# A change to a kernel

A Trainium2 kernel in raw Bass for eight cores. Each change is traced through the code before it is run; then its result is given, and at the end why.

## The inputs

From the reference program:

~~~python
D_MODEL = 1024
BATCH = 8
SEQ = 2048
DEPTH = 2
DEC_BATCH = 128
DEC_SEQ = 8
PAST_LEN = 16384
D_MIX = D_MODEL
D_A = D_MIX // 2
A_HEADS = 8
A_HEAD_DIM = D_A // A_HEADS
CHUNK = 128
D_B = D_MIX // 4
CONV_B = 31
D_C = D_MIX - D_A - D_B
CONV_C = 3
D_IN = 2 * D_A + 2 * D_B + 3 * D_C
D_FF = 4 * D_MODEL
EPS = 1e-6
def setup_inputs(seed: int = 0) -> dict:
    key = jax.random.key(seed)
    ks = jax.random.split(key, 24)
    nrm = lambda k, shp, sc: jax.random.normal(k, shp, jnp.float32) * sc
    return {
        "x_prompt": nrm(ks[0], (BATCH, SEQ, D_MODEL), 1.0),
        "x_sample": nrm(ks[1], (DEC_BATCH, DEC_SEQ, D_MODEL), 1.0),
        "state_conv_b": nrm(ks[2], (DEPTH, DEC_BATCH, CONV_B - 1, D_B), 0.5),
        "state_conv_c": nrm(ks[3], (DEPTH, DEC_BATCH, CONV_C - 1, D_C), 0.5),
        "norm1_g": 1.0 + nrm(ks[4], (DEPTH, D_MODEL), 0.02),
        "w_in": nrm(ks[5], (DEPTH, D_MODEL, D_IN), D_MODEL ** -0.5),
        "a_ln_g": 1.0 + nrm(ks[6], (DEPTH, D_A), 0.02),
        "a_ln_b": nrm(ks[7], (DEPTH, D_A), 0.02),
        "a_ws": nrm(ks[8], (DEPTH, A_HEADS, CHUNK, CHUNK), CHUNK ** -0.5),
        "a_bias": 1.0 + nrm(ks[9], (DEPTH, A_HEADS, CHUNK), 0.02),
        "b_conv_w": nrm(ks[10], (DEPTH, CONV_B, D_B), CONV_B ** -0.5),
        "b_conv_b": nrm(ks[11], (DEPTH, D_B), 0.02),
        "b_ln_g": 1.0 + nrm(ks[12], (DEPTH, D_B), 0.02),
        "b_ln_b": nrm(ks[13], (DEPTH, D_B), 0.02),
        "c_conv_w": nrm(ks[14], (DEPTH, CONV_C, D_C), CONV_C ** -0.5),
        "w_out": nrm(ks[15], (DEPTH, D_MIX, D_MODEL), D_MIX ** -0.5),
        "norm2_g": 1.0 + nrm(ks[16], (DEPTH, D_MODEL), 0.02),
        "w_ff1": nrm(ks[17], (DEPTH, D_MODEL, D_FF), D_MODEL ** -0.5),
        "w_ff2": nrm(ks[18], (DEPTH, D_FF, D_MODEL), D_FF ** -0.5),
        "norm_f_g": 1.0 + nrm(ks[19], (D_MODEL,), 0.02),
    }
~~~

## The kernel

This version passes the check below. Parts that the changes do not touch are left out, as marked.

~~~python
import numpy as np
from contextlib import ExitStack
import concourse.bass as bass
import concourse.mybir as mybir
from concourse.bass_utils import run_bass_kernel_spmd
F32 = mybir.dt.float32
BF16 = mybir.dt.bfloat16
AF = mybir.ActivationFunctionType
ALU = mybir.AluOpType
D = 1024
DA = 512
DB = 256
# ... lines 13 to 23 left out
PIECES = [(0, 0, 2), (0, 2, 4), (0, 6, 6), (0, 12, 5), (1, 0, 6), (1, 6, 6), (1, 12, 5)]
# ... lines 25 to 27 left out
NTF = [p[2] for p in PIECES]
NBLK = 4
POS = ["A3", "A4", "N2", "A5", "A6", "A7", "A8", "A9", "B", "N1", "A1", "A2", "K", "C1", "C2", "D"]
WEIGHT = [2, 2, 2, 2, 2, 2, 2, 2, 2, 2, 2, 2, 4, 4, 3, 2]
WINDOW = [((1, "A6"), (3, "A8")), ((3, "A9"), (6, "A8")), ((6, "A9"), (9, "A8")), ((9, "A9"), (12, "A8")), ((12, "A9"), (15, "A8")),
          ((15, "A9"), (18, "N2"))]
WCOL = [(1280, 256), (1024, 256), (1792, 256), (2048, 256), (512, 512), (0, 512), (1536, 256)]
def ly(m):
    return m // 9
def isamp(m):
    return m % 9 == 8
def nt(m):
    return 1 if isamp(m) else 2
# ... lines 41 to 47 left out
    return 0 if m == 0 else 2 * m - 1
def qn2(m):
    return 2 * m + 2 if m < NM - 1 else 2 * NM - 1
NSEQ = [nt(0)] + [n for m in range(NM) for n in ([nt(m + 1)] if m + 1 < NM else []) + [nt(m)]]
def NC(q):
# ... lines 53 to 61 stand in the diff
    return sum(2 * NBLK * NTF[i] for i in range(k))
def unit1(k, b, i):
    ng = len(groups1(k))
    if b == 0:
        j, uh = i // 8, i // 4 % 2
# ... lines 67 to 76 left out
def slotuse(t, k):
    return sum(1 for i in range(k + 1) if t < NTF[i])
# ... lines 79 to 82 left out
def piece_of(l, t):
    for k in range(NK):
        if FLY[k] == l and FT0[k] <= t < FT0[k] + NTF[k]:
# ... lines 86 to 88 left out
def last_group(k):
    return group_of(FLY[k], FT0[k] + NTF[k] - 1)
# ... lines 91 to 95 left out
def early_tiles(k, j):
    t0, n = groups1(k)[j]
    cut = tile0(last_group(k)) - FT0[k]
    return t0, min(t0 + n, cut) - t0
# ... lines 100 to 103 left out
def f1_late(m):
    return any(u[0] < ending(m) and u[2] == 1 for u in units_at(m + 1, "N2"))
def kept(m):
    return sum(1 for i in range(m + 1) if ending(i) is None)
def finals(k, t):
    return sum(NTF[i] for i in range(k) if FLY[i] == L - 1) + t
def stage_units(k):
    u = []
    for b in range(NBLK):
        u += [(k, b, 1, i) for i in range(n1u(k))]
        u += [(k, b, 2, i) for i in range(2 * NTF[k])]
# ... lines 115 to 122 left out
        units = stage_units(k)
# ... lines 124 to 132 left out
def units_at(m, pos):
    return PLACE.get(m * len(POS) + POS.index(pos), [])
class Sems:
    pass
def build_nc():
# ... lines 138 to 145 left out
    norm1_g = din("norm1_g", [L, D])
    w_in = din("w_in", [L, D, DIN])
# ... lines 148 to 156 left out
    w_out = din("w_out", [L, D, D])
    norm2_g = din("norm2_g", [L, D])
    w_ff1 = din("w_ff1", [L, D, DFF])
    w_ff2 = din("w_ff2", [L, DFF, D])
    norm_f_g = din("norm_f_g", [D])
    y_o = dout("y", [T, D])
# ... lines 163 to 167 left out
    xm = [nc.dram_tensor("xm%d" % i, [T, D], F32).ap() for i in range(L)]
    xf = nc.dram_tensor("xf", [T, D], F32).ap()
    hd = [nc.dram_tensor("hd%d" % i, [17, 128, D], BF16).ap() for i in range(L)]
# ... lines 171 to 173 left out
    with ExitStack() as es:
# ... lines 175 to 179 left out
        Wout = sb("Wout", [128, 8, D], BF16)
        W = [sb("W%d" % i, [128, 8, 512], BF16) for i in range(4)]
        XF = sb("XF", [128, 6, D], F32)
        h2T = sb("h2T", [128, 6, 8, 128], BF16)
        aT = sb("aT", [128, 8, 768], BF16)
        XM = [sb("XM%d" % i, [128, 2, D], F32) for i in range(2)]
        xn = sb("xn", [128, 2, D], BF16)
        gb = [sb("gb%d" % i, [128, D], F32) for i in range(2)]
        hT = sb("hT", [128, 8, 256], BF16)
        uv = sb("uv", [128, 2, D], BF16)
        cat = sb("cat", [128, 8, 256], BF16)
        gv = sb("gv", [128, 2, DA], F32)
        G = sb("G", [128, 2, 286], F32)
        CX = sb("CX", [128, 2, 258], F32)
# ... lines 194 to 199 left out
        ident = sb("ident", [128, 128], F32)
# ... lines 201 to 204 left out
        gfb = sb("gfb", [128, D], F32)
        rlt = sb("rlt", [128, 3 * 384], BF16)
# ... lines 207 to 209 left out
        mhalf = sb("mhalf", [128, 2], F32)
        tab = sb("tab", [128, 1], F32)
        nst = sb("nst", [128, 2, 3, 2], F32)
        vst = sb("vst", [128, 2, 10], F32)
# ... lines 214 to 220 stand in the diff
        psb = [p[:].bitcast(BF16) for p in ps]
        uT = uv[:, 0, :].rearrange("p (c t) -> p c t", c=4)
        vn = uv[:, 1, :].rearrange("p (t c) -> p t c", t=2)
        h2s = uv[:].rearrange("p t (c n) -> p t c n", c=8)
# ... lines 225 to 256 left out
        def bank_sp(m, i):
            return (2 if m == 0 else 5) + i
        def bank_c1(m):
            return 0 if m == 0 else 7
        def bank_c2(m):
# ... lines 262 to 267 stand in the diff
            return ap.rearrange("p (q t) -> p q t", q=NQ)
        S = Sems()
        S.cst = sem("cst")
        S.wm = [sem("wm0"), sem("wm1")]
        S.bias = [sem("bias0"), sem("bias1")]
        S.win = [sem("win%d" % i) for i in range(7)]
        S.wout = sem("wout")
        S.w = [sem("w%d" % i) for i in range(4)]
        S.xml = [sem("xml0"), sem("xml1")]
        S.lnl = sem("lnl")
        S.hst = sem("hst")
        S.gfl = sem("gfl")
        S.h2l = [sem("h2l0"), sem("h2l1")]
        S.gb = [sem("gb0"), sem("gb1")]
        S.xfl = [sem("xfl%d" % i) for i in range(6)]
        S.setl = sem("setl")
        S.xms = [sem("xms0"), sem("xms1")]
        S.hds = sem("hds")
        S.xfs = [sem("xfs%d" % i) for i in range(6)]
        S.spill = sem("spill")
        S.sto = sem("sto")
        S.stp = sem("stp")
        S.ovs = sem("ovs")
        S.consts = sem("consts")
        S.selm = sem("selm")
        S.tril = sem("tril")
        S.p_cst = sem("p_cst")
        S.d_cst = sem("d_cst")
        S.p_ws = sem("p_ws")
        S.a_ws = sem("a_ws")
        S.p_sel = sem("p_sel")
        S.a_sel = sem("a_sel")
        S.p_bd = sem("p_bd")
        S.d_bd = sem("d_bd")
        S.p_rs = sem("p_rs")
        S.d_bb = sem("d_bb")
        S.p_hl = sem("p_hl")
        S.a_hl = sem("a_hl")
        S.a_sq = sem("a_sq")
        S.o_ne = sem("o_ne")
        S.o_rs = sem("o_rs")
        S.d_xn = sem("d_xn")
        S.p_nt = sem("p_nt")
        S.a_nv = sem("a_nv")
        S.p_c = sem("p_c")
        S.p_g = sem("p_g")
        S.p_x = sem("p_x")
        S.p_a = sem("p_a")
        S.p_v = sem("p_v")
        S.p_u = sem("p_u")
        S.p_b = sem("p_b")
        S.p_sp = sem("p_sp")
        S.a_tcp = sem("a_tcp")
        S.a_th = sem("a_th")
        S.a_gv = sem("a_gv")
        S.a_u = sem("a_u")
        S.d_cxh = sem("d_cxh")
        S.d_cx = sem("d_cx")
        S.d_gh = sem("d_gh")
        S.d_g = sem("d_g")
        S.d_cc = sem("d_cc")
        S.d_yc = sem("d_yc")
        S.d_vs = sem("d_vs")
        S.o_vr = sem("o_vr")
        S.d_vn = sem("d_vn")
        S.d_vo = sem("d_vo")
        S.d_mix = sem("d_mix")
        S.d_ya = sem("d_ya")
        S.d_tap = sem("d_tap")
        S.p_ct = sem("p_ct")
        S.d_ys = sem("d_ys")
        S.o_yr = sem("o_yr")
        S.d_yt = sem("d_yt")
        S.p_yb = sem("p_yb")
        S.a_yb = sem("a_yb")
        S.p_wo = sem("p_wo")
        S.d_wo = sem("d_wo")
        S.a_sc = sem("a_sc")
        S.p_st = sem("p_st")
        S.a_st = sem("a_st")
        S.p_sp8 = sem("p_sp8")
        S.a_sp8 = sem("a_sp8")
        S.p_f1 = sem("p_f1")
        S.a_rl = sem("a_rl")
        S.a_f = sem("a_f")
        S.p_f2 = sem("p_f2")
        S.d_x = sem("d_x")
        S.a_zs = sem("a_zs")
        S.o_ze = sem("o_ze")
        S.o_zr = sem("o_zr")
        S.d_y = sem("d_y")
        NHL = 5
        NSS = 5
# ... lines 361 to 368 left out
        def sync_engine(sp):
            def load_x(m):
# ... lines 371 to 376 left out
                if m == 10:
                    sp.wait_ge(S.d_vo, 3)
                t0, n = tile0(m), nt(m)
# ... lines 380 to 388 left out
                if isamp(m):
                    sp.dma_start(out=XM[s][:, 1, 0:512], in_=a_ln_g[ly(m):ly(m) + 1, :].partition_broadcast(128)).then_inc(S.lnl, 16)
                    sp.dma_start(out=XM[s][:, 1, 512:1024], in_=a_ln_b[ly(m):ly(m) + 1, :].partition_broadcast(128)).then_inc(S.lnl, 16)
# ... lines 392 to 402 left out
            def store_x(m):
                s, t0, n = m % 2, tile0(m), nt(m)
# ... lines 405 to 407 left out
            def store_h(m):
                t0, n = tile0(m), nt(m)
# ... lines 410 to 412 left out
            def load_h2(k, j):
                t0, n = early_tiles(k, j)
                if n <= 0:
                    return
                sp.wait_ge(S.p_f1, b1(k))
                sp.wait_ge(S.hds, 16 * kept(group_of(FLY[k], FT0[k] + t0 + n - 1)))
                sp.dma_start(out=h2T[:, t0:t0 + n, :, :].rearrange("p t c n -> p t (c n)"),
                             in_=hd[FLY[k]][FT0[k] + t0:FT0[k] + t0 + n].rearrange("t p f -> p t f")).then_inc(S.h2l[j], 16)
# ... lines 421 to 433 left out
            def store_tile(k, t):
                r = (FT0[k] + t) * 128
                if FLY[k] < L - 1:
                    sp.wait_ge(S.d_x, b2(k) + 7 * NTF[k] + t + 1)
# ... lines 438 to 441 left out
            def units(us):
                for (k, b, kind, i) in us:
                    if kind == 1 and b == NBLK - 1 and i == n1u(k) - 1 and k + 1 < NK:
                        for j in range(len(groups1(k + 1))):
                            load_h2(k + 1, j)
                    if kind == 2 and b == NBLK - 1 and i >= NTF[k]:
                        store_tile(k, i - NTF[k])
                        if i == 2 * NTF[k] - 1 and k + 1 < NK:
                            load_xf(k + 1)
# ... lines 451 to 464 left out
            def store_prompt_states(l):
                sp.wait_ge(S.a_sp8, 2 * l + 1)
                sp.dma_start(out=ncbp_o[l, :, :], in_=xnf[0:30, 0:256]).then_inc(S.stp, 16)
                sp.wait_ge(S.a_sp8, 2 * l + 2)
                sp.dma_start(out=nccp_o[l, :, :], in_=xnf[0:2, 256:512]).then_inc(S.stp, 16)
            def store_states(l):
                n = NSS * l
# ... lines 472 to 498 left out
            for m in range(NM):
# ... lines 500 to 505 left out
                if m > 0:
                    if m + 1 < NM:
                        load_x(m + 1)
                    second_norm(m - 1)
# ... lines 510 to 522 stand in the diff
                if m == 8:
                    reload()
                if isamp(m):
                    store_prompt_states(ly(m))
                for pos in ("K", "C1", "C2"):
                    units(units_at(m, pos))
                if m > 0:
                    store_x(m)
                if isamp(m):
                    store_states(ly(m))
                units(units_at(m, "D"))
# ... lines 534 to 536 left out
            units(units_at(NM, "N2"))
# ... lines 538 to 540 left out
            sp.wait_ge(S.sto, 16 * NSS * L)
            sp.wait_ge(S.stp, 16 * 2 * L)
            sp.wait_ge(S.ovs, 16 * L)
        def tensor_engine(pe):
# ... lines 545 to 552 left out
            def a1(m):
                pe.wait_ge(S.win[0], 32 * (ly(m) + 1))
# ... lines 555 to 561 left out
            def a2(m):
                pe.wait_ge(S.win[1], 32 * (ly(m) + 1))
# ... lines 564 to 569 left out
            def a3(m):
                pe.wait_ge(S.win[2], 32 * (ly(m) + 1))
# ... lines 572 to 578 left out
            def a4(m):
                pe.wait_ge(S.win[3], 32 * (ly(m) + 1))
# ... lines 581 to 583 left out
            def av(m, tt):
                if tt == 0:
                    pe.wait_ge(S.win[4], 32 * (ly(m) + 1))
# ... lines 587 to 593 left out
            def au(m, j):
                if j == 0:
                    pe.wait_ge(S.win[5], 32 * (ly(m) + 1))
# ... lines 597 to 602 left out
            def a9(m):
                pe.wait_ge(S.win[6], 32 * (ly(m) + 1))
# ... lines 605 to 607 left out
            def spatial(m):
# ... lines 609 to 615 left out
                R = BD if isamp(m) else wsT
# ... lines 617 to 643 left out
            def n2(m):
# ... lines 645 to 650 left out
                if isamp(m):
                    pe.wait_ge(S.a_st, NSS * (ly(m) + 1))
                norm_t(qn2(m), NB2)
            def hist(m):
# ... lines 655 to 661 left out
                for c in range(2):
                    ins = pe.transpose(ps[4][:, c * 128:c * 128 + r], hst[0:r, c * 128:(c + 1) * 128], ident[0:r, 0:r])
                ins.then_inc(S.p_hl, 1)
            def prompt_states(m):
                l = ly(m)
                if m + 1 < NM:
                    pe.wait_ge(S.a_nv, NC(qn1(m + 1) + 1))
                pe.wait_ge(S.d_yc, m + 1)
# ... lines 670 to 678 stand in the diff
                if m == 0:
                    pe.wait_ge(S.d_bb, 8)
                elif m + 1 < NM:
                    pe.wait_ge(S.a_nv, NC(qn1(m + 1) + 1))
                else:
                    pe.wait_ge(S.a_u, 2 * NM)
                for tt in range(nt(m)):
                    for c in range(2):
                        ins = pe.transpose(ps[bank_c1(m)][:, tt * 256 + c * 128:tt * 256 + (c + 1) * 128], acc[:, c, tt * 128:(tt + 1) * 128], ident[:])
                    ins.then_inc(S.p_ct, 1)
            def c2(m):
# ... lines 690 to 695 left out
                if isamp(m):
                    pe.wait_ge(S.a_sp8, 2 * (ly(m) + 1))
                for c in range(2):
                    for tt in range(nt(m)):
                        ins = pe.transpose(ps[bank_c2(m)][:, c * n + tt * 128:c * n + (tt + 1) * 128], yt[:, tt, c * 128:(c + 1) * 128], ident[:])
                    ins.then_inc(S.p_yb, 1)
            def wo(m):
                pe.wait_ge(S.wout, 64 * (ly(m) + 1))
# ... lines 704 to 716 left out
            def states(m):
                n = NSS * ly(m)
                pe.wait_ge(S.a_sc, 4 * (ly(m) + 1))
# ... lines 720 to 722 left out
                for s4 in range(4):
                    if s4 >= 2:
                        pe.wait_ge(S.a_st, n + s4 - 1)
                    for c in range(2):
                        ins = pe.transpose(ps[6 + s4 % 2][0:120, c * 128:(c + 1) * 128], [tcp, th][c][:, s4 * 120:(s4 + 1) * 120], ident[:])
                    ins.then_inc(S.p_st, 1)
                pe.wait_ge(S.a_st, n + 3)
                for c in range(2):
                    ins = pe.transpose(ps[6][0:32, c * 128:(c + 1) * 128], [tcp, th][c][:, 480:512], ident[:])
                ins.then_inc(S.p_st, 1)
            def setup(l):
# ... lines 734 to 738 left out
                for hg in range(2):
                    for j in range(4):
                        ins = pe.transpose(ps[2 + hg][:, j * 128:(j + 1) * 128], Wm[l][:, hg * 4 + j, :], ident[:])
# ... lines 742 to 762 left out
            def f1(k, b, i):
                u = b1(k) + b * n1u(k) + i
                uh, j, hc = unit1(k, b, i)
                t0, n_t = groups1(k)[j]
# ... lines 767 to 773 left out
                if u >= 2:
                    pe.wait_ge(S.a_rl, u - 1)
# ... lines 776 to 782 left out
            def f2(k, b, i):
                u = b2(k) + b * 2 * NTF[k] + i
                half, t = i // NTF[k], i % NTF[k]
                if t == 0:
                    pe.wait_ge(S.w[2 + half], 32 * (k * NBLK + b + 1))
                pe.wait_ge(S.a_f, b1(k) + b * n1u(k) + squares_for(k, b, t))
# ... lines 789 to 792 left out
                for c in range(8):
                    ins = pe.matmul(ps[2 + u % 2][:], lhsT=aT[:, c, t * 128:(t + 1) * 128], rhs=W[2 + half][:, c, :], start=(c == 0),
                                    stop=(c == 7))
                ins.then_inc(S.p_f2, 1)
            def units(us):
                for (k, b, kind, i) in us:
                    if kind == 1:
                        f1(k, b, i)
                    else:
                        f2(k, b, i)
# ... lines 803 to 805 left out
            pe.transpose(ps[0][:, 0:128], cstA, ident[:]).then_inc(S.p_cst, 1)
            pe.transpose(ps[1][:, 0:NCST], cstB[0:NCST, :], ident[0:NCST, 0:NCST]).then_inc(S.p_cst, 1)
# ... lines 808 to 810 left out
            for m in range(NM):
# ... lines 812 to 821 left out
                units(units_at(m, "N2"))
                av(m, 0)
                units(units_at(m, "A5"))
                if nt(m) == 2:
                    av(m, 1)
                units(units_at(m, "A6"))
                au(m, 0)
                units(units_at(m, "A7"))
                au(m, 1)
                units(units_at(m, "A8"))
                a9(m)
                units(units_at(m, "A9"))
                spatial(m)
                units(units_at(m, "B"))
                if m + 1 < NM:
                    n1(m + 1)
                units(units_at(m, "N1"))
                if m + 1 < NM:
                    a1(m + 1)
                units(units_at(m, "A1"))
                if m + 1 < NM:
                    a2(m + 1)
                units(units_at(m, "A2"))
                hist(m)
                if isamp(m):
                    prompt_states(m)
                units(units_at(m, "K"))
                c1(m)
                units(units_at(m, "C1"))
# ... lines 851 to 859 stand in the diff
            units(units_at(NM, "N2"))
            units(stage_units(NK - 1))
        def scalar_engine(act):
            def norm_sq(m, q):
                if q > 0:
                    act.wait_ge(S.p_nt, NC(q))
                for tt in range(nt(m)):
                    if q == qn2(m):
                        act.wait_ge(S.d_wo, 2 * TI(m) + 2 * tt + 2)
                    ins = act.activation(out=xn[:, tt, :], in_=xmix(m, tt) if q == qn2(m) else XM[m % 2][:, tt, :], func=AF.Square, scale=1.0 / 32.0,
# ... lines 870 to 874 left out
            def n1v(m):
                if m > 0:
                    act.wait_ge(S.p_b, m)
                for tt in range(nt(m)):
                    act.wait_ge(S.p_nt, NC(qn1(m)) + tt + 1)
                    act.activation(out=hT[:, :, tt * 128:(tt + 1) * 128], in_=psb[[7, 4][tt]].rearrange("p (c n) -> p c n", c=8),
                                   func=AF.Copy).then_inc(S.a_nv, 1)
            def n2s(m):
                if isamp(m):
                    act.wait_ge(S.stp, 32 * (ly(m) + 1))
                norm_sq(m, qn2(m))
            def n2v(m):
# ... lines 887 to 890 left out
                elif k > 0:
                    act.wait_ge(S.p_f1, b1(k))
                for tt in range(nt(m)):
                    act.wait_ge(S.p_nt, NC(qn2(m)) + tt + 1)
                    dst = h2s[:, tt, :, :] if k is None else h2T[:, tile0(m) - FT0[k] + tt, :, :]
                    act.activation(out=dst, in_=psb[6 + tt].rearrange("p (c n) -> p c n", c=8), func=AF.Copy
# ... lines 897 to 903 left out
            def a3(m):
# ... lines 905 to 909 left out
                if m == 9:
                    act.wait_ge(S.p_st, NSS)
                act.activation(out=tcp[:, :n], in_=ps[4][:, :n], func=AF.Copy).then_inc(S.a_tcp, 1)
            def av(m, tt):
# ... lines 914 to 918 left out
                act.activation(out=gv[:, tt, :], in_=ps[4 + tt][:], func=AF.Gelu_apprx_tanh).then_inc(S.a_gv, 1)
# ... lines 920 to 926 left out
            def hist(m):
# ... lines 928 to 931 left out
                for c in range(2):
                    if i < 4:
                        act.activation(out=GS[:, c, i * 4:(i + 1) * 4, 0:30],
                                       in_=ps[4][:, c * 128:c * 128 + 120].rearrange("p (q t) -> p q t", q=4), func=AF.Copy,
                                       scale=2.0).then_inc(S.a_hl, 1)
                    else:
                        act.activation(out=CXS[:, c, :, 0:2], in_=q3(ps[4][:, c * 128:c * 128 + 32]), func=AF.Copy).then_inc(S.a_hl, 1)
            def c2(m):
# ... lines 940 to 942 left out
                if m == 9:
                    act.wait_ge(S.sto, 16 * NSS)
                act.activation(out=tab[:], in_=mhalf[:, 0:1], func=AF.Silu)
                act.wait_ge(S.p_yb, 2 * m + 2)
                for c in range(2):
                    act.activation(out=cat[:, 4 + c, :n], in_=ps[bank_c2(m)][:, c * n:(c + 1) * n], func=AF.Silu, scale=blg(ly(m), c),
                                   bias=blb(ly(m), c)).then_inc(S.a_yb, 1)
# ... lines 950 to 961 stand in the diff
                act.wait_ge(S.p_wo, 2 * TI(m + 1))
# ... lines 963 to 968 stand in the diff
                                   ).then_inc(S.a_st, 1)
                act.wait_ge(S.p_st, n + 5)
                act.activation(out=hst[0:32, :], in_=ps[6][0:32, 0:256], func=AF.Copy).then_inc(S.a_st, 1)
            def setup(l):
                for hg in range(2):
                    act.wait_ge(S.p_ws, 2 * l + hg + 1)
                    act.activation(out=WSL[l][:, hg * 4:(hg + 1) * 4, :], in_=ps[2 + hg][:].rearrange("p (c t) -> p c t", c=4),
                                   func=AF.Copy).then_inc(S.a_ws, 1)
                for hg in range(2):
                    act.wait_ge(S.p_sel, 2 * l + hg + 1)
                    if l > 0:
                        act.wait_ge(S.p_bd, 2 * l)
                    act.activation(out=tmx[hg], in_=ps[hg][0:8, :], func=AF.Copy).then_inc(S.a_sel, 1)
            def f1(k, b, i):
                u = b1(k) + b * n1u(k) + i
# ... lines 984 to 993 stand in the diff
                    square(k, b, i)
            def square(k, b, i):
                u = b1(k) + b * n1u(k) + i
                uh, j, hc = unit1(k, b, i)
                t0, n_t = groups1(k)[j]
                if uh == 0 and hc == 0 and k + b > 0:
# ... lines 1000 to 1006 stand in the diff
                act.wait_ge(S.a_f, b1(k + 1))
                if z >= 1:
                    act.wait_ge(S.a_zs, z)
                if z >= 2:
                    act.wait_ge(S.o_zr, z - 1)
                act.activation(out=junk[:], in_=XF[:, t, :], func=AF.Square, scale=1.0 / 32.0, accum_out=fst[:, z % 2, 0:1]
                               ).then_inc(S.a_zs, 1)
            def units(us):
                for (k, b, kind, i) in us:
                    if kind == 1:
                        f1(k, b, i)
                    elif FLY[k] == L - 1 and b == NBLK - 1 and i >= NTF[k]:
                        final_sq(k, i - NTF[k])
# ... lines 1020 to 1022 left out
            for m in range(NM):
# ... lines 1024 to 1033 left out
                units(units_at(m, "N2"))
# ... lines 1035 to 1037 left out
                units(units_at(m, "A5"))
                if nt(m) == 2:
                    av(m, 1)
                units(units_at(m, "A6"))
                au(m, 0)
                units(units_at(m, "A7"))
# ... lines 1044 to 1046 left out
                units(units_at(m, "A8"))
                units(units_at(m, "A9"))
                units(units_at(m, "B"))
                if m + 1 < NM:
                    n1v(m + 1)
                units(units_at(m, "N1"))
                if m + 1 < NM:
                    a2(m + 1)
                units(units_at(m, "A1"))
                units(units_at(m, "A2"))
                hist(m)
                if isamp(m):
                    prompt_states(m)
                units(units_at(m, "K"))
                units(units_at(m, "C1"))
                c2(m)
                units(units_at(m, "C2"))
# ... lines 1064 to 1069 stand in the diff
            n2v(NM - 1)
            units(units_at(NM, "N2"))
            units(stage_units(NK - 1))
        def vector_engine(dve):
            taps = [0]
            def tap(m):
                l = ly(m)
# ... lines 1077 to 1079 left out
                if isamp(m):
# ... lines 1081 to 1083 left out
                if i == 0:
                    dve.wait_ge(S.d_g, m + 1)
                    if isamp(m):
# ... lines 1087 to 1091 left out
                if k == 0:
                    ins = dve.tensor_scalar(out=dst, in0=src, scalar1=bcw(l, 0, c), scalar2=bcb(l, c), op0=ALU.mult, op1=ALU.add)
                else:
                    dve.wait_ge(S.d_tap, taps[0] - 1)
                    ins = dve.scalar_tensor_tensor(out=dst, in0=src, scalar=bcw(l, k, c), in1=dst, op0=ALU.mult, op1=ALU.add)
# ... lines 1097 to 1101 left out
            def norm_x(m, q, i):
                dve.wait_ge(S.o_rs, q + 1)
                dve.wait_ge(S.gb[i], 16 * (ly(m) + 1))
                for tt in range(nt(m)):
                    dve.scalar_tensor_tensor(out=xn[:, tt, :], in0=xmix(m, tt) if i == 1 else XM[m % 2][:, tt, :], scalar=nst[:, q % 2, 2, tt:tt + 1], in1=gb[i][:],
                                             op0=ALU.mult, op1=ALU.mult).then_inc(S.d_xn, 1)
            def cx(m):
                n = 128 * nt(m)
                if isamp(m):
                    pass
                elif m % 9 == 0:
                    dve.memset(CX[:, :, 0:2], 0.0).then_inc(S.d_cxh, 1)
                else:
                    dve.wait_ge(S.d_cx, m)
                    dve.tensor_copy(out=CX[:, :, 0:2], in_=CX[:, :, 256:258]).then_inc(S.d_cxh, 1)
                dve.wait_ge(S.p_x, m + 1)
                dve.wait_ge(S.a_tcp, m + 1)
                if isamp(m):
                    for c in range(2):
                        ins = dve.tensor_tensor(out=CXS[:, c, :, 2:10], in0=q3(ps[5][:, c * n:(c + 1) * n]),
                                                in1=q3(tcp[:, c * n:(c + 1) * n]), op=ALU.mult)
                else:
                    if m == 9:
                        dve.wait_ge(S.p_sp8, 2)
                    dve.wait_ge(S.d_cxh, halos(m))
                    ins = dve.tensor_tensor(out=CX[:, :, 2:258], in0=ps[5][:].rearrange("p (c t) -> p c t", c=2),
                                            in1=tcp[:].rearrange("p (c t) -> p c t", c=2), op=ALU.mult)
                ins.then_inc(S.d_cx, 1)
            def glu(m):
                n = 128 * nt(m)
                if isamp(m):
# ... lines 1133 to 1140 left out
                if isamp(m):
                    for c in range(2):
                        ins = dve.scalar_tensor_tensor(out=GS[:, c, :, 30:38], in0=q3(th[:, c * n:(c + 1) * n]), scalar=1.0,
                                                       in1=q3(ps[6][:, c * n:(c + 1) * n]), op0=ALU.add, op1=ALU.mult)
                else:
                    if m == 9:
                        dve.wait_ge(S.p_sp8, 2)
                    dve.wait_ge(S.d_gh, halos(m))
                    ins = dve.scalar_tensor_tensor(out=G[:, :, 30:286], in0=th[:].rearrange("p (c t) -> p c t", c=2), scalar=1.0,
                                                   in1=ps[6][:].rearrange("p (c t) -> p c t", c=2), op0=ALU.add, op1=ALU.mult)
                ins.then_inc(S.d_g, 1)
            def vstat(m, tt):
                v = TI(m) + tt
                dve.wait_ge(S.a_gv, v + 1)
                dve.bn_stats(out=vst[:, tt, 0:6], in_=gv[:, tt, :]).then_inc(S.d_vs, 1)
                dve.wait_ge(S.d_vs, 3 * v + 1)
                dve.bn_aggr(out=vst[:, tt, 6:8], in_=vst[:, tt, 0:6]).then_inc(S.d_vs, 1)
                dve.wait_ge(S.d_vs, 3 * v + 2)
                dve.tensor_scalar(out=vst[:, tt, 8:9], in0=vst[:, tt, 7:8], scalar1=EPS, scalar2=None, op0=ALU.add).then_inc(S.d_vs, 1)
            def convc(m, k):
                l = ly(m)
                n = 128 * nt(m)
                if k == 0:
                    dve.wait_ge(S.d_cx, m + 1)
                    if isamp(m):
# ... lines 1166 to 1169 left out
                    if m == 9:
                        dve.wait_ge(S.p_st, NSS)
                for c in range(2):
                    i = 6 * m + 2 * k + c
                    if isamp(m):
                        src, dst = CXS[:, c, :, k:k + 8], q3(accC[:, c, :n])
                    else:
                        src, dst = CX[:, c, k:k + n], accC[:, c, :n]
                    if k == 0:
                        ins = dve.tensor_scalar(out=dst, in0=src, scalar1=ccw(l, 0, c), scalar2=None, op0=ALU.mult)
                    else:
                        dve.wait_ge(S.d_cc, i - 1)
                        ins = dve.scalar_tensor_tensor(out=dst, in0=src, scalar=ccw(l, k, c), in1=dst, op0=ALU.mult, op1=ALU.add)
                    ins.then_inc(S.d_cc, 1)
            def vnorm(m):
                for tt in range(nt(m)):
                    v = TI(m) + tt
                    if tt == 0:
                        dve.wait_ge(S.o_vr, m + 1)
                        if m > 0:
# ... lines 1190 to 1205 stand in the diff
                dve.wait_ge(S.d_cc, 6 * (m + 1))
                if m > 0:
                    dve.wait_ge(S.p_wo, 2 * TI(m))
                if m == 9:
                    dve.wait_ge(S.sto, 16 * NSS)
                dve.tensor_tensor(out=cat[:, 6:8, :n], in0=ps[4][:, 0:2 * n].rearrange("p (c t) -> p c t", c=2), in1=accC[:, :, :n],
                                  op=ALU.mult).then_inc(S.d_yc, 1)
            def ya(m, i):
                l = ly(m)
# ... lines 1215 to 1223 left out
                for blk in (2 * i, 2 * i + 1):
                    o = (blk % 2) * 256
                    if isamp(m):
# ... lines 1227 to 1231 left out
                    dve.scalar_tensor_tensor(out=z, in0=z, scalar=lng(l, blk), in1=bs, op0=ALU.mult, op1=ALU.add).then_inc(S.d_mix, 1)
                dve.wait_ge(S.d_mix, 4 * m + 2 * i + 2)
                dve.tensor_tensor(out=cat[:, 2 * i:2 * i + 2, :n], in0=p[:].rearrange("p (c t) -> p c t", c=2)[:, :, :n],
                                  in1=uT[:, 2 * i:2 * i + 2, :n], op=ALU.mult).then_inc(S.d_ya, 1)
            def ystat(m):
# ... lines 1237 to 1244 left out
                dve.tensor_scalar(out=yst[:, 0:n, 8], in0=yst[:, 0:n, 7], scalar1=EPS, scalar2=None, op0=ALU.add).then_inc(S.d_ys, 1)
            def ynorm(m):
                dve.wait_ge(S.o_yr, m + 1)
                dve.wait_ge(S.d_cx, m + 1)
                for tt in range(nt(m)):
                    dve.tensor_scalar(out=yt[:, tt, :], in0=ps[bank_c1(m)][:, tt * 256:(tt + 1) * 256], scalar1=yst[:, tt, 6:7],
                                      scalar2=yst[:, tt, 9:10], op0=ALU.subtract, op1=ALU.mult).then_inc(S.d_yt, 1)
            def wo(m):
                if m == 0:
                    dve.wait_ge(S.p_sel, 4)
                for tt in range(nt(m)):
                    for half in range(2):
# ... lines 1257 to 1259 left out
                        dve.tensor_tensor(out=xmix(m, tt)[:, h], in0=ps[bank_wo(m, 2 * tt + half)][:], in1=XM[m % 2][:, tt, h], op=ALU.add
                                          ).then_inc(S.d_wo, 1)
            def setup(l):
                for hg in range(2):
                    dve.wait_ge(S.p_bd, 2 * l + hg + 1)
                    dve.tensor_tensor(out=BDL[l][:, hg * 4:(hg + 1) * 4, :], in0=ps[2 + hg][:].rearrange("p (c t) -> p c t", c=4),
                                      in1=Msk.unsqueeze(1).broadcast_to([128, 4, 128]), op=ALU.mult).then_inc(S.d_bd, 1)
                dve.wait_ge(S.p_rs, l + 1)
                dve.wait_ge(S.bias[l], 128)
                for blk in range(4):
                    dve.scalar_tensor_tensor(out=BBL[l][:, blk, :], in0=ps[0][:, blk * 128:(blk + 1) * 128], scalar=lnb(l, blk),
                                             in1=BBL[l][:, blk, :], op0=ALU.mult, op1=ALU.add).then_inc(S.d_bb, 1)
            def f2(k, b, i):
                u = b2(k) + b * 2 * NTF[k] + i
                half, t = i // NTF[k], i % NTF[k]
# ... lines 1275 to 1280 left out
                if b > 0:
                    dve.wait_ge(S.d_x, u - 2 * NTF[k] + 1)
                x = XF[:, t, half * 512:(half + 1) * 512]
                dve.tensor_tensor(out=x, in0=ps[2 + u % 2][:], in1=x, op=ALU.add).then_inc(S.d_x, 1)
            def final(k, t):
# ... lines 1286 to 1288 left out
                dve.scalar_tensor_tensor(out=XF[:, t, :], in0=XF[:, t, :], scalar=fst[:, z % 2, 2:3], in1=gfb[:], op0=ALU.mult,
                                         op1=ALU.mult).then_inc(S.d_y, 1)
            def units(us, m, fill=4):
                for (k, b, kind, i) in us:
                    if kind == 2:
                        f2(k, b, i)
                        if FLY[k] == L - 1 and b == NBLK - 1:
                            if i > NTF[k]:
                                final(k, i - NTF[k] - 1)
                            if i == 2 * NTF[k] - 1:
                                final(k, NTF[k] - 1)
                    if m is not None:
                        some_taps(m, 3 if kind == 1 else 1)
                if m is not None and not us:
                    some_taps(m, fill)
            TAPS = dict(C1=4, C2=8, D=12, A3=16, A4=20, N2=24, A5=28, A6=33, A7=38, A8=43, A9=46, N1=48, A1=53, A2=58)
            def even(m, pos):
                if m is not None and m < 3:
                    some_taps(m, max(0, TAPS[pos] + 62 * m - taps[0]))
# ... lines 1308 to 1335 left out
            dve.tensor_scalar(out=cA[:, 0:124], in0=ps[0][:, 0:124], scalar1=0.5, scalar2=None, op0=ALU.mult).then_inc(S.d_cst, 1)
# ... lines 1337 to 1341 left out
            for m in range(NM):
# ... lines 1343 to 1346 left out
                even(m, "A3")
# ... lines 1348 to 1350 left out
                even(m, "A4")
                convc(m, 0)
                units(units_at(m, "N2"), m, 9)
                even(m, "N2")
                vstat(m, 0)
                units(units_at(m, "A5"), m)
                even(m, "A5")
                if nt(m) == 2:
                    vstat(m, 1)
                units(units_at(m, "A6"), m)
                even(m, "A6")
                convc(m, 1)
                units(units_at(m, "A7"), m)
                even(m, "A7")
                vnorm(m)
                convc(m, 2)
                units(units_at(m, "A8"), m)
                even(m, "A8")
                yc(m)
                units(units_at(m, "A9"), m)
                even(m, "A9")
                if m + 1 < NM:
                    norm_x(m + 1, qn1(m + 1), 0)
                units(units_at(m, "B"), None if m + 1 < NM else m)
                ya(m, 0)
# ... lines 1376 to 1384 stand in the diff
                if m + 1 < NM:
                    glu(m + 1)
                ystat(m)
                at_c1 = units_at(m, "C1")
                if m + 1 < NM:
# ... lines 1390 to 1395 left out
                even(nx, "C1")
                units(units_at(m, "C2"), nx, 9)
                even(nx, "C2")
                wo(m)
                units(units_at(m, "D"), nx, 9)
                even(nx, "D")
# ... lines 1402 to 1404 left out
            units(units_at(NM, "N2"), None)
            units(stage_units(NK - 1), None)
        def gpsimd_engine(pool):
# ... lines 1408 to 1418 left out
            def load_w(B, j):
                if B >= NK * NBLK:
                    return
                k, b = B // NBLK, B % NBLK
# ... lines 1423 to 1430 left out
            def norm(q, n):
                pool.wait_ge(S.a_sq, q + 1)
                s = nst[:, q % 2]
                pool.tensor_scalar(out=s[:, 1, 0:n], in0=s[:, 0, 0:n], scalar1=EPS, scalar2=None, op0=ALU.add).then_inc(S.o_ne, 1)
                pool.wait_ge(S.o_ne, q + 1)
                pool.tensor_tensor(out=s[:, 2, 0:n], in0=s[:, 1, 0:n], in1=mhalf[:, 0:n], op=ALU.pow).then_inc(S.o_rs, 1)
            def vpow(m):
                n = nt(m)
                pool.wait_ge(S.d_vs, 3 * TI(m + 1))
                pool.tensor_tensor(out=vst[:, 0:n, 9], in0=vst[:, 0:n, 8], in1=mhalf[:, 0:n], op=ALU.pow).then_inc(S.o_vr, 1)
# ... lines 1441 to 1444 left out
            def final(k, t):
# ... lines 1446 to 1450 left out
                pool.tensor_scalar(out=s[:, 1:2], in0=s[:, 0:1], scalar1=EPS, scalar2=None, op0=ALU.add).then_inc(S.o_ze, 1)
                pool.wait_ge(S.o_ze, z + 1)
                pool.tensor_tensor(out=s[:, 2:3], in0=s[:, 1:2], in1=mhalf[:, 0:1], op=ALU.pow).then_inc(S.o_zr, 1)
            def units(us):
                for (k, b, kind, i) in us:
                    B = k * NBLK + b
                    if kind == 1 and last_use(k, b, i):
                        pool.wait_ge(S.p_f1, b1(k) + b * n1u(k) + i + 1)
                        load_w(B + 1, unit1(k, b, i)[0])
                    if kind == 2 and i % NTF[k] == NTF[k] - 1:
                        pool.wait_ge(S.p_f2, b2(k) + b * 2 * NTF[k] + i + 1)
                        load_w(B + 1, 2 + i // NTF[k])
                    if kind == 2 and FLY[k] == L - 1 and b == NBLK - 1 and i >= NTF[k]:
                        final(k, i - NTF[k])
# ... lines 1465 to 1469 left out
            pool.memset(ident[:], 0.0).then_inc(S.consts, 1)
# ... lines 1471 to 1476 left out
            pool.tensor_copy(out=ident_bf[:], in_=ident[:]).then_inc(S.consts, 1)
# ... lines 1478 to 1572 left out
~~~

## The check

Each version is built for the chip and then run in the instruction-level simulator with its race detector on. The run must end, and the outputs must be finite and agree with the reference within bounds. A version can fail by a data race, a semaphore race, a deadlock, NaN or inf, wrong values, a read of memory that it has not written, or a refusal by the build. The simulator fills memory that was never written with NaN and refuses most reads of bytes that still belong to an earlier tile.

## Change 1, to the kernel above

~~~diff
--- before.py
+++ after.py
@@ -53,9 +53,11 @@
     return sum(NSEQ[:q])
 def groups1(k):
     n = NTF[k]
-    return [(0, n)] if n <= 2 else [(0, (n + 1) // 2), ((n + 1) // 2, n // 2)]
+    return [(0, n)] if n in (2, 4) else [(0, (n + 1) // 2), ((n + 1) // 2, n // 2)]
 def n1u(k):
     return 8 * len(groups1(k))
+def rl_depth(k):
+    return (2, 512) if NTF[k] == 4 else (3, 384)
 def b1(k):
     return sum(NBLK * n1u(i) for i in range(k))
 def b2(k):
@@ -214,7 +216,6 @@
         yst = sb("yst", [128, 2, 10], F32)
         fst = sb("fst", [128, 2, 3], F32)
         ps = [es.enter_context(nc.psum_tensor("ps%d" % i, [128, 512], F32)) for i in range(8)]
-        rl = [rlt[:, i * 384:(i + 1) * 384] for i in range(3)]
         junk = rlt[:, 0:D]
         accC = th[:].rearrange("p (c t) -> p c t", c=2)
         xnf = xn[:].rearrange("p t d -> p (t d)").bitcast(F32)
@@ -262,6 +263,9 @@
             return 1 if m == 0 else 4
         def bank_wo(m, i):
             return i if m == 0 else 4 + i
+        def rl(k, u):
+            n, w = rl_depth(k)
+            return rlt[:, u % n * w:(u % n + 1) * w]
         def xmix(m, tt):
             return XF[:, tt, :] if m == 0 else XM[m % 2][:, tt, :]
         def q3(ap):
@@ -510,13 +514,12 @@
                 if m == 9:
                     sp.wait_ge(S.d_xn, NC(qn2(8) + 1))
                     load_gb(1, 1)
-                for pos in ("N2", "A5", "A6", "A7", "A8"):
+                for pos in ("N2", "A5", "A6", "A7", "A8", "A9", "B", "N1", "A1"):
                     units(units_at(m, pos))
                 if isamp(m):
                     sp.wait_ge(S.d_vo, 3 * (ly(m) + 1))
                     sp.dma_start(out=vs_o[ly(m), :, :], in_=gv[:, 1, :]).then_inc(S.ovs, 16)
-                for pos in ("A9", "B", "N1", "A1", "A2"):
-                    units(units_at(m, pos))
+                units(units_at(m, "A2"))
                 if m == 0:
                     spill()
                     sp.dma_start(out=gfb[:], in_=norm_f_g.unsqueeze(0).partition_broadcast(128)).then_inc(S.gfl, 16)
@@ -670,9 +673,8 @@
                 for c in range(2):
                     ins = pe.transpose(ps[4][0:30, c * 128:(c + 1) * 128], G[:, c, 256:286], ident[:])
                 ins.then_inc(S.p_sp8, 1)
-                pe.wait_ge(S.a_sp8, 2 * l + 1)
                 for c in range(2):
-                    ins = pe.transpose(ps[4][0:2, c * 128:(c + 1) * 128], CX[:, c, 256:258], ident[:])
+                    ins = pe.transpose(ps[4][0:2, 256 + c * 128:384 + c * 128], CX[:, c, 256:258], ident[:])
                 ins.then_inc(S.p_sp8, 1)
             def c1(m):
                 pe.wait_ge(S.d_tap, 62 * (m + 1))
@@ -851,9 +853,9 @@
                 c2(m)
                 units(units_at(m, "C2"))
                 wo(m)
+                units(units_at(m, "D"))
                 if isamp(m):
                     states(m)
-                units(units_at(m, "D"))
             units(units_at(NM, "A3"))
             units(units_at(NM, "A4"))
             n2(NM - 1)
@@ -950,12 +952,10 @@
             def prompt_states(m):
                 l = ly(m)
                 act.wait_ge(S.p_nt, NC(qn1(min(m + 1, NM - 1)) + 1))
-                act.wait_ge(S.p_sp8, 2 * l + 1)
+                act.wait_ge(S.p_sp8, 2 * l + 2)
                 act.activation(out=xnf[0:30, 0:256], in_=ps[4][0:30, 0:256], func=AF.Copy, scale=0.5).then_inc(S.a_sp8, 1)
-                act.wait_ge(S.p_sp8, 2 * l + 2)
-                act.activation(out=xnf[0:2, 256:512], in_=ps[4][0:2, 0:256], func=AF.Copy).then_inc(S.a_sp8, 1)
+                act.activation(out=xnf[0:2, 256:512], in_=ps[4][0:2, 256:512], func=AF.Copy).then_inc(S.a_sp8, 1)
             def states(m):
-                n = NSS * ly(m)
                 act.wait_ge(S.p_yb, 2 * (m + 1))
                 act.wait_ge(S.d_g, min(m + 2, NM))
                 act.wait_ge(S.d_cx, m + 1)
@@ -963,6 +963,8 @@
                 for c in range(2):
                     act.activation(out=q3([tcp, th][c][:, 0:480]), in_=GS[:, c, :, 8:38], func=AF.Copy).then_inc(S.a_sc, 1)
                     act.activation(out=q3([tcp, th][c][:, 480:512]), in_=CXS[:, c, :, 8:10], func=AF.Copy).then_inc(S.a_sc, 1)
+            def states_out(m):
+                n = NSS * ly(m)
                 for s4 in range(4):
                     act.wait_ge(S.p_st, n + s4 + 1)
                     act.activation(out=so[0:120, s4, :], in_=ps[6 + s4 % 2][0:120, 0:256], func=AF.Copy, scale=0.5
@@ -984,10 +986,10 @@
                 n = 128 * groups1(k)[unit1(k, b, i)[1]][1]
                 act.wait_ge(S.p_f1, u + 1)
                 if u >= 3:
-                    act.wait_ge(S.a_f, u - 2)
+                    act.wait_ge(S.a_f, max(u - rl_depth(k)[0] + 1, b1(k)))
                 if b == 0 and i < 3 and finals(k, 0) > 0:
                     act.wait_ge(S.a_zs, finals(k, 0))
-                act.activation(out=rl[u % 3][:, :n], in_=ps[u % 2][:, :n], func=AF.Relu).then_inc(S.a_rl, 1)
+                act.activation(out=rl(k, u)[:, :n], in_=ps[u % 2][:, :n], func=AF.Relu).then_inc(S.a_rl, 1)
                 if i > 0:
                     square(k, b, i - 1)
                 if i == n1u(k) - 1:
@@ -1000,7 +1002,7 @@
                     pk, pb = (k, b - 1) if b > 0 else (k - 1, NBLK - 1)
                     act.wait_ge(S.p_f2, b2(pk) + (pb * 2 + 1) * NTF[pk] + min(t0 + n_t, NTF[pk]))
                 act.wait_ge(S.a_rl, u + 1)
-                act.activation(out=aT[:, hc, t0 * 128:(t0 + n_t) * 128], in_=rl[u % 3][:, :128 * n_t], func=AF.Square).then_inc(S.a_f, 1)
+                act.activation(out=aT[:, hc, t0 * 128:(t0 + n_t) * 128], in_=rl(k, u)[:, :128 * n_t], func=AF.Square).then_inc(S.a_f, 1)
             def final_sq(k, t):
                 z = finals(k, t)
                 act.wait_ge(S.d_x, b2(k) + 7 * NTF[k] + t + 1)
@@ -1064,6 +1066,8 @@
                 if isamp(m):
                     states(m)
                 units(units_at(m, "D"))
+                if isamp(m):
+                    states_out(m)
                 n2s(m)
             units(units_at(NM, "A3"))
             units(units_at(NM, "A4"))
@@ -1190,16 +1194,16 @@
                             h2s_read(dve, m - 1)
                     dve.tensor_scalar(out=vn[:, tt, :], in0=gv[:, tt, :], scalar1=vst[:, tt, 6:7], scalar2=vst[:, tt, 9:10],
                                       op0=ALU.subtract, op1=ALU.mult).then_inc(S.d_vn, 1)
-                if isamp(m):
-                    l = ly(m)
-                    x = XM[m % 2][:, 1, :]
-                    dve.tensor_scalar(out=gv[:, 1, :], in0=gv[:, 0, :], scalar1=vst[:, 0, 6:7], scalar2=vst[:, 0, 9:10],
-                                      op0=ALU.subtract, op1=ALU.mult).then_inc(S.d_vo, 1)
-                    dve.wait_ge(S.lnl, 32 * (l + 1))
-                    dve.wait_ge(S.d_vo, 3 * l + 1)
-                    dve.tensor_tensor(out=gv[:, 1, :], in0=gv[:, 1, :], in1=x[:, 0:512], op=ALU.mult).then_inc(S.d_vo, 1)
-                    dve.wait_ge(S.d_vo, 3 * l + 2)
-                    dve.tensor_tensor(out=gv[:, 1, :], in0=gv[:, 1, :], in1=x[:, 512:1024], op=ALU.add).then_inc(S.d_vo, 1)
+            def vout(m):
+                l = ly(m)
+                x = XM[m % 2][:, 1, :]
+                dve.tensor_scalar(out=gv[:, 1, :], in0=gv[:, 0, :], scalar1=vst[:, 0, 6:7], scalar2=vst[:, 0, 9:10],
+                                  op0=ALU.subtract, op1=ALU.mult).then_inc(S.d_vo, 1)
+                dve.wait_ge(S.lnl, 32 * (l + 1))
+                dve.wait_ge(S.d_vo, 3 * l + 1)
+                dve.tensor_tensor(out=gv[:, 1, :], in0=gv[:, 1, :], in1=x[:, 0:512], op=ALU.mult).then_inc(S.d_vo, 1)
+                dve.wait_ge(S.d_vo, 3 * l + 2)
+                dve.tensor_tensor(out=gv[:, 1, :], in0=gv[:, 1, :], in1=x[:, 512:1024], op=ALU.add).then_inc(S.d_vo, 1)
             def yc(m):
                 n = 128 * nt(m)
                 dve.wait_ge(S.p_b, m + 1)
@@ -1376,9 +1380,12 @@
                 units(units_at(m, "N1"), m, 0)
                 even(m, "N1")
                 ya(m, 1)
-                for pos in ("A1", "A2"):
-                    units(units_at(m, pos), m)
-                    even(m, pos)
+                units(units_at(m, "A1"), m)
+                even(m, "A1")
+                if isamp(m):
+                    vout(m)
+                units(units_at(m, "A2"), m)
+                even(m, "A2")
                 units(units_at(m, "K"), m)
                 some_taps(m, 62)
                 nx = m + 1 if m + 1 < NM else None
~~~

### Trace

1. The diff in its order.
   - `groups1` puts NTF 4 (only k=1) into one group (0,4). This moves `n1u(1)` from 16 to 8, `b1`, unit placement and the widths in `ps[0/1]`.
   - `rl_depth`/`rl(k, u)` replace the list of three 384-column slots on `rlt` [128,1152]. k=1 gets two slots of 512.
   - Sync: the `vs_o` store moves from after A8 to after A1.
   - PE `prompt_states`: the CX transposes go to `ps[4][0:2, 256:512]`, and the `a_sp8` wait is removed.
   - PE loop: D units now come before `states`.
   - ACT `prompt_states`: one wait on `p_sp8` 2l+2, then two copies.
   - ACT `states` is split; `states_out` comes after the D units.
   - ACT `f1`: the slot wait becomes `max(u - depth + 1, b1(k))`, and `square` reads `rl(k, u)`.
   - DVE: `vout` is cut from `vnorm` and runs after A1.

2. Shapes for k=1. `b1(1)` = 4·8 = 32 and `b1(2)` = 64. A unit covers 4·128 = 512 columns, which is 2 KiB of fp32. The Trainium skill's PSUM page states that one matmul output fits one bank of 512 fp32, so `ps[u%2]` is exactly full. The `aT` write spans 0:512 of 768. Two slots of 512 take 1024 of the 1152 `rlt` columns. All fit.

3. Do relu slots collide where the depth changes?
   - k=0 ends with u=30 in columns 0:384 and u=31 in 384:768.
   - u=32 writes 0:512 and overlaps both. It waits `a_f` ≥ max(31, 32) = 32, so every earlier square is complete.
   - u=33 writes 512:1024 and waits 32, which suffices.
   - u=34 reuses slot 0 and waits 33, so square 32 is done. That square was issued inside `f1` of u=33, after its relu. A middle trip, u=50, waits 49 in the same way.
   - k=2: u=64 is slot 1 (384:768), over both old slots, and waits 64. u=65 and u=66 wait max(63,64) and max(64,64). u=67 waits 65, which covers square 64.
   - Every awaited square is already issued: `if i == n1u(k) - 1:` issues the last one before the next block. ACT therefore cannot wait on its own future.
   - `junk` (columns 0:1024) is first used in layer 1. k≥5 still waits `a_zs` on units 0..2, which take all three slots.

4. Do the single group's inputs arrive? k=1 covers tiles 2..5, its last group is 2, and `cut` = 4−2 = 2.
   - `early_tiles(1,0)` = (0,2). The old j=1 had 0 early tiles and `load_h2` returned. The set of DMAs is therefore unchanged, one on `h2l[0]`.
   - The group now mixes two loaded tiles and two written by `n2v(2)`. k=2's second group (3,3) with cut 4 was already mixed.
   - The waits inside PE `f1` and the helper counting `h2l` are left out. k=0 already had one group, so that form of group list is not new. In queue order `n2(2)` and `n2v(2)` stand in iteration 3 before the window (3,"A9").

5. Can the new placement block `n2v(5)`, which waits for `p_f1` ≥ 64? The window's weight is 23 + 37 + 37 + 14 = 111. There are 64 units, the last 8 of kind 2, so a proportional placement puts the last kind 1 near the start of iteration 6. That is before N2, and `f1_late` handles a kind 1 at N2. The placement code itself is left out. The `aT` reuse wait on entering k=1 is `p_f2` ≥ 14 + min(4,2) = 16. On entering k=2 it takes min(3,4) = 3, then min(6,4) = 4 tiles. Both name all overlapping tiles.

6. `prompt_states` without the middle wait. G goes to columns 0:256 and CX to 256:384 and 384:512, so they are disjoint.
   - ACT reads only after `p_sp8` ≥ 2l+2, when both transposes are complete, so PE and ACT do not meet in bank 4 here.
   - Before them, `n1v` tile 1 and `yc` read bank 4. PE waits `a_nv` (when m+1 < NM) and `d_yc` m+1.
   - Is the upper half free of a later conflict? The next PE write of bank 4 is `c2`, which for a sample waits `a_sp8` ≥ 2(l+1). `c1` uses bank 7.
   - `first_mm` clears bits and not data, by the same page, so the G half survives the CX transposes.
   - The two `a_sp8` increments still rise to 2l+1 and 2l+2, so the two stores read finished bytes. `glu(9)` and `cx(9)` still wait `p_sp8` ≥ 2 before overwriting G and CX.

7. Can `states` deadlock across engines? PE order is wo, D units, states. ACT order is states (copies), D units, states_out, n2s.
   - ACT's D units need PE's D units, which precede PE `states`. PE `states` needs `a_sc` (before D on ACT) and `a_st` n+1.. from `states_out`, which stands at the same place. No cycle follows there.
   - Sync still has `store_states(ly(m))` before `units(units_at(m, "D"))`, and it now waits for `a_st` increments after D. A cycle would need a D unit at m=8 or 17 that consumes a load which sync issues at that D. Those loads are `load_h2(k+1)` and `load_xf(k+1)`, used in the next window. Windows start at A9 of 3, 6, 9, 12, 15, and k=6 starts after the loop, so none starts at (8,D) or (17,D). Weights are loaded by `load_w` on Pool. The question closes.

8. Buffers held longer by the split.
   - `tcp`: `a3(9)` waits `p_st` ≥ NSS. `accC` lies on `th`, and `convc(9, 0)` also waits `p_st`.
   - `so` is written after `p_wo` ≥ 2·TI(m+1), a wait kept in `states`, earlier on the same queue. `n` is defined anew in `states_out`; the printed lines of the shortened `states` do not use it.
   - Banks 6 and 7: `n2` waits `a_st` ≥ NSS(l+1). D units use banks 0 to 3. Within `states`, s4=2 waits n+1 and s4=3 waits n+2, matching the bank reuse.

9. `vout` after A1.
   - It reads `gv[:, 0, :]`, `vst[:, 0, 6:10]` and `XM[m % 2][:, 1, :]`. `vnorm` waited `o_vr` and consumed the same gv earlier on DVE, and `lnl` is still waited.
   - Is `gv[:, 0]` overwritten too soon by `av(9,0)`? Its own waits are left out. ACT first passes `n2s(8)`, which waits `d_wo` for group 8. DVE issues that `wo` after `vout`, whose second operation waits `d_vo` 3l+1. The first read is therefore complete before `d_wo` rises.
   - `gv[:, 1]` and the `ovs` DMA keep their increments. `vstat(9)` and `vpow(9)` rewrite `vst` only after this chain.
   - `XM[0][:, 1]`: `load_x(9)` uses XM[1], and `load_x(10)` waits `d_vo` ≥ 3. `wo(8)` writes tile 0 only. m=17 has no successor.
   - Sync waits `d_vo` 3(l+1) after its A1 units, the place where DVE now produces it. Nothing printed on DVE before A1 needs a later sync load.

10. Weighing. No fault follows from the printed lines. The riskiest new access is u=32's 512-column relu over two old 384-column slots, closed by `max(u - rl_depth(k)[0] + 1, b1(k))`. Next is the longer-lived `gv[:, 0]`, closed by the `d_wo` chain. What remains open is the left-out helper code for group counts and placement, which one-group k=0 already exercises. The forecast is a pass.

Verdict before the run: it passes the check (chance of passing: 88 in 100).

### Result

The version passed the check. It also gave the right result on a Trainium2 chip.

## Why change 1 passed

A near version failed with a data race:

~~~text
PsumBankConflict: PSUM bank conflict (core 0): Activation READ(ps4) and the earlier PE WRITE(ps4) both use PSUM bank 4, partitions 0-31, and nothing orders them: the earlier instruction is PE instruction #3592 and engine Activation is only synchronized with PE instructions through #3590.
Prior Instruction I-4350 :  PE Matmult out=[dt.float32@ps4_set+384:[[512, 2], [1, 128]]] in=[dt.float32@ident_set:[[128, 128], [1, 128]], dt.float32@CX_set+514:[[516, 128], [1, 2]]] start_tensor_calc=True stop_tensor_calc=True is_transpose=True tile_size=(128, 32) tile_position=(0, 0)  update:S[p_sp8]++1
[cut]
~~~

From that version to this one:

~~~diff
--- before.py
+++ after.py
@@ -953,7 +953,6 @@
                 l = ly(m)
                 act.wait_ge(S.p_nt, NC(qn1(min(m + 1, NM - 1)) + 1))
-                act.wait_ge(S.p_sp8, 2 * l + 1)
+                act.wait_ge(S.p_sp8, 2 * l + 2)
                 act.activation(out=xnf[0:30, 0:256], in_=ps[4][0:30, 0:256], func=AF.Copy, scale=0.5).then_inc(S.a_sp8, 1)
-                act.wait_ge(S.p_sp8, 2 * l + 2)
                 act.activation(out=xnf[0:2, 256:512], in_=ps[4][0:2, 256:512], func=AF.Copy).then_inc(S.a_sp8, 1)
             def states(m):
~~~

The place that could most easily have broken is PSUM bank 4 in `prompt_states`. The change removes `pe.wait_ge(S.a_sp8, 2 * l + 1)`, so PE issues the CX transposes straight after the G transposes. They go to other columns (`256 + c * 128:384 + c * 128`) but to the same bank and the same partitions 0-31.

The near version let the first Activation copy start at `act.wait_ge(S.p_sp8, 2 * l + 1)`, when only the G transposes were sure to have finished. Its message names a PE write at `ps4_set+384` from `CX_set+514`, the second CX transpose, which carries `S[p_sp8]++1`. It is PE #3592, while Activation is synchronized only through #3590. The reader's own line is cut, but it is the copy of `ps[4][0:30, 0:256]`: the second copy waits for `2 * l + 2`, the count that #3592 raises. The bytes are disjoint, so the fault is the bank conflict.

The rule is in the message and on the skill's PSUM page: two engines in one bank and 32-partition quadrant at once collide, even on disjoint columns.

`act.wait_ge(S.p_sp8, 2 * l + 2)` before both copies keeps this version right: both transpose pairs are complete before Activation reads. In the kernel before the change, the removed `a_sp8` wait gave that protection by holding the CX transposes until the G copy was done.

The trace in hindsight. The forecast was right. Step 6 decided it: "ACT reads only after `p_sp8` ≥ 2l+2", which is the very line that separates this version from the near one. Step 10 ranked the 512-column relu slot as the riskiest access instead; the near run shows only the bank 4 wait at work, and no failing run of the relu wait is shown. Steps 4, 5, 9 and 10 rested partly on left-out lines: the `h2l` counting, the placement of units, the waits of `av`. The result settles those doubts for this build. No run of a version with the relu wait weakened is shown here.

To carry over. When a change drops the wait between two PE writes to one PSUM bank and moves the second to other columns, check that the other engine's first read waits for the last PE write, because disjoint columns of one bank and quadrant still collide.
